# A change to a kernel

A Trainium2 kernel in raw Bass. Each change is traced through the code before it is run; then its result is given, and at the end why.

## The inputs

From the reference program:

~~~python
D_MODEL = 1024
BATCH = 1
SEQ = 256
DEPTH = 1
DEC_BATCH = 1
DEC_SEQ = 512
PAST_LEN = 128
GRID_W = 64
D_MIX = D_MODEL
D_ATTN = D_MIX // 2
D_CONV = D_MIX - D_ATTN
HEAD_DIM = 64
N_HEADS = D_ATTN // HEAD_DIM
NA_ROWS_MAX = 8
NA_COLS = 16
CONV_WIDTH = 31
N_GROUPS = 4
EXPERTS_PER_GROUP = 8
N_EXPERTS = N_GROUPS * EXPERTS_PER_GROUP
TOP_K = 2
D_EXPERT = D_MODEL // 2
MOE_BLOCK = 128
EPS = 1e-6
D_IN = 3 * D_ATTN + 2 * D_CONV
kernel_name = 'hymba_natten_conformer_hmoe_encoder'
_drawn_inputs = setup_inputs
def setup_inputs(seed: int = 0) -> dict:
    key = jax.random.key(seed)
    ks = jax.random.split(key, 24)
    f32 = jnp.float32
    nrm = lambda k, s, sc: jax.random.normal(k, s, f32) * sc
    return {
        'x_prompt': nrm(ks[0], (BATCH, SEQ, D_MODEL), 1.0),
        'x_sample': nrm(ks[1], (DEC_BATCH, DEC_SEQ, D_MODEL), 1.0),
        'norm1_g': 1.0 + nrm(ks[2], (DEPTH, D_MODEL), 0.02),
        'w_in': nrm(ks[3], (DEPTH, D_MODEL, D_IN), D_MODEL ** -0.5),
        'rpb': nrm(ks[4], (DEPTH, N_HEADS, 2 * NA_ROWS_MAX - 1, 2 * NA_COLS - 1), 0.1),
        'attn_out_g': 1.0 + nrm(ks[5], (DEPTH, D_ATTN), 0.02),
        'conv_w': nrm(ks[6], (DEPTH, CONV_WIDTH, D_CONV), CONV_WIDTH ** -0.5),
        'conv_b': nrm(ks[7], (DEPTH, D_CONV), 0.02),
        'conv_ln_g': 1.0 + nrm(ks[8], (DEPTH, D_CONV), 0.02),
        'conv_ln_b': nrm(ks[9], (DEPTH, D_CONV), 0.02),
        'conv_out_g': 1.0 + nrm(ks[10], (DEPTH, D_CONV), 0.02),
        'w_out': nrm(ks[11], (DEPTH, D_MIX, D_MODEL), D_MIX ** -0.5),
        'norm2_g': 1.0 + nrm(ks[12], (DEPTH, D_MODEL), 0.02),
        'w_group': nrm(ks[13], (DEPTH, D_MODEL, N_GROUPS), D_MODEL ** -0.5),
        'b_group': nrm(ks[14], (DEPTH, N_GROUPS), 0.01),
        'w_expert': nrm(ks[15], (DEPTH, N_GROUPS, D_MODEL, EXPERTS_PER_GROUP), D_MODEL ** -0.5),
        'b_expert': nrm(ks[16], (DEPTH, N_GROUPS, EXPERTS_PER_GROUP), 0.01),
        'w_e_gate': nrm(ks[17], (DEPTH, N_EXPERTS, D_MODEL, D_EXPERT), D_MODEL ** -0.5),
        'w_e_up': nrm(ks[18], (DEPTH, N_EXPERTS, D_MODEL, D_EXPERT), D_MODEL ** -0.5),
        'w_e_down': nrm(ks[19], (DEPTH, N_EXPERTS, D_EXPERT, D_MODEL), D_EXPERT ** -0.5),
        'final_g': 1.0 + nrm(ks[20], (D_MODEL,), 0.02),
    }
def setup_inputs(seed=0):
    import zlib
    import numpy as np
    out = dict(_drawn_inputs(seed))
    spreads = {}
    factors = {'conv_ln_g': 2.76,
     'conv_out_g': 2.671,
     'b_group': 15.766,
     'b_expert': 15.764,
     'final_g': 8.711,
     'attn_out_g': 4.898,
     'conv_ln_b': 5.516,
     'norm2_g': 3.916}
    for name, (base, spread) in spreads.items():
        noise = np.random.default_rng([zlib.crc32(name.encode()), seed]).standard_normal(out[name].shape)
        drawn = base * np.exp(spread * noise) if base else spread * noise
        out[name] = __import__('jax').numpy.asarray(drawn.astype(out[name].dtype))
    for name, factor in factors.items():
        out[name] = (out[name] * factor).astype(out[name].dtype)
    return out
~~~

## The kernel

This version passes the check below. Parts that the changes do not touch are left out, as marked.

~~~python
from contextlib import ExitStack
import numpy as np
import concourse.bass as bass
from concourse import mybir
ALU = mybir.AluOpType
ACT = mybir.ActivationFunctionType
F32 = mybir.dt.float32
F32R = mybir.dt.float32r
I32 = mybir.dt.int32
U32 = mybir.dt.uint32
AX = mybir.AxisListType
P = 128
D = 1024
KD = D // P
GRID = 64
LS, LP = 512, 256
T = LS + LP
NT = T // P
# ... lines 19 to 22 left out
JC = (D - DA) // P
# ... lines 24 to 28 left out
E = G * EG
F = 512
KF = F // P
BLK = 64
MAXB = 2 * T // BLK + E
NR = G + E
MAXN = T // BLK
SLOTS8 = NT + 2
MAXPAIRS = (MAXB - 3) // 2
NB = MAXB + 2
# ... lines 39 to 53 left out
CHUNKS = [("conv", 0), ("conv", 1), ("v", 0), ("v", 1), ("qk", 0), ("conv", 2), ("qk", 1), ("qk", 2), ("conv", 3), ("qk", 3)]
# ... lines 55 to 57 left out
EARLY_RUNS = tuple(2 * CHUNKS.index(("v", 1)) + sub for sub in range(2))
OUT_COLS = 512
OUT_CHUNKS = 2 * D // OUT_COLS
# ... lines 61 to 66 stand in the diff
        return 3 * DA + P * i + (0 if sub else D - DA)
    if kind == "qk":
# ... lines 69 to 75 left out
COST = dict(part=1.42, narrow=1.47, ht=0.9, sc=0.65, tn=0.45, va=0.6, inv=1.42, mean=1.28, var=0.75, rows=1.5, ssc=2.9, asum=0.75,
            po=2.85, tnh=1.7, lgt=0.9,
            lo=1.24, tap=1.04, first=0.7, last=1.75, bias=1.5, sh=1.05, rinv=0.2, norm=1.05, alo=1.03, wlo=2.3, xc=0.97, rstd=0.2,
            zn=0.97, clo=1.02, sscc=0.2, ssac=0.2, px=0.78, h2=1.29,
            hi=1.07, strip=0.84, ex=2.05, tc=0.62, vo=0.95, ahi=0.92, asq=0.84, sqx=0.84, silu=1.03, chi=0.95, csq=0.84, whi=1.95,
            sq2=1.27, tch=1.05, rootl=1.6, roota=1.6, rootc=1.6, root2=0.9, load=4.7, rawl=5.0, wload=6.5, raws=0.1)
ENGINES = dict(PE="win ht sc tn va inv mean var rows ssc asum po tnh lgt",
               DVE="glu lo tap bias sh rinv norm alo wlo xc rstd zn clo sscc ssac px h2",
               ACT="out hi strip ex tc vo ahi asq sqx silu chi csq whi sq2 tch",
               POOL="rootl roota rootc root2", DMA="load rawl wload raws")
ENGINE = {what: engine for engine, names in ENGINES.items() for what in names.split()}
FIRST = dict(win=50, ht=1, sc=10, tn=8, va=8, inv=7, mean=15, var=2, rows=0, ssc=3, asum=6, po=45, tnh=20, lgt=2,
             glu=0, lo=1, tap=60, bias=20, sh=5, rinv=4, norm=4, alo=12, wlo=15, xc=9, rstd=0, zn=9, clo=9, sscc=0, ssac=2, px=1, h2=0,
# ... lines 89 to 91 left out
HANDOVER, LANDING, PATIENCE, SWITCH = 0.13, 2.0, dict(DVE=0.25), 1.3
def parts():
    work, before = {}, {}
    def add(name, after, cost=None):
        work[name] = (COST[name[0]] if cost is None else cost, {d for d in after if d is not None})
    def in_line(name, after, cost=None, line=None):
        key = line or name[0]
        add(name, list(after) + [before.get(key)], cost)
        before[key] = name
    groups = list(GROUP_AT)
    for n, (c, g) in enumerate(groups):
        kind, i = CHUNKS[c]
        for q in range(parts_of(c, g)):
            after = []
            if q == 0:
                after += [("lo", 2 * c), ("lo", 2 * c + 1)] if kind == "v" else [("lo", 2 * c + g // 2)]
                after += [taker(*groups[n - 2])] if n >= 2 else []
            in_line(("win", c, g, q), after, COST["narrow" if kind == "v" or g % 2 else "part"], "win")
# ... lines 110 to 180 left out
        after = [("wlo", n)]
# ... lines 182 to 204 left out
def plan():
# ... lines 206 to 209 left out
    for name, (_, after) in work.items():
        for d in after:
            followers.setdefault(d, []).append(name)
    ready, free, over, order, table = {e: {} for e in ENGINES}, dict.fromkeys(ENGINES, 0.0), {}, [], None
    def release(name):
        engine, at = ENGINE[name[0]], 5.0 if name[0] == "strip" else 0.0
        for d in work[name][1]:
            other = ENGINE[d[0]]
# ... lines 218 to 222 left out
    while len(order) < len(work):
# ... lines 224 to 230 left out
        if needs and needs != table:
            cost, table = cost + SWITCH, needs
        free[engine] = over[name] = now + cost
        order.append(name)
        for other in followers.get(name, ()):
            missing[other] -= 1
            if not missing[other]:
                release(other)
# ... lines 239 to 248 left out
def taken_out():
    out, copies = {}, 0
    for (c, g), n in GROUP_AT.items():
        kind, i = CHUNKS[c]
        if kind == "conv":
# ... lines 254 to 260 left out
def copies_after(kind, i):
    c = CHUNKS.index((kind, i))
    return TAKEN_OUT[GROUP_AT[c, groups_of(c) - 1]][1]
def run_freed(run):
    c, sub = divmod(run, 2)
    return GROUP_AT[c, NT - 1 if CHUNKS[c][0] == "v" else 2 * sub + 1] + 1
# ... lines 267 to 274 stand in the diff
            return x_s[0].rearrange("(r c) d -> c r d", c=GRID)[n * t:n * t + n]
        n = P // RP
        return x_p[0].rearrange("(r c) d -> c r d", c=GRID)[n * (t - NTS):n * (t - NTS) + n]
    with ExitStack() as ctx:
        def sb(name, shape, dt=F32):
            return ctx.enter_context(nc.sbuf_tensor(name, shape, dt))
        def sem(name):
            return ctx.enter_context(nc.semaphore(name))
        ZW = HALO + LS + HALO + LP + HALO
        CW = ZW - 2 * HALO
        with ExitStack() as early:
            def at(name, shape, dt=F32):
                return early.enter_context(nc.sbuf_tensor(name, shape, dt))[:]
            qk = at("qk", [P, 2, 4, T])
            qT, kT = qk[:, 0, :, :], qk[:, 1, :, :]
            hT = at("hT", [P, 2, 2, KD // 2, T], F32R)
# ... lines 291 to 294 left out
        x = sb("x", [P, NT, D])[:]
        with ExitStack() as middle:
            middle.enter_context(nc.sbuf_tensor("under_hT", [P, 2 * KD * T], F32R))
            wo_split0 = middle.enter_context(nc.sbuf_tensor("wo_split0", [P, 2, JC, OUT_COLS], F32R))[:]
            wo_raw = [middle.enter_context(nc.sbuf_tensor(f"wo_raw{b}", [P, JC, OUT_COLS], F32))[:] for b in range(2)]
            wo_split1 = middle.enter_context(nc.sbuf_tensor("wo_split1", [P, 2, JC, OUT_COLS], F32R))[:]
            wo_split = [wo_split0, wo_split1]
# ... lines 302 to 307 stand in the diff
            w_early = middle.enter_context(nc.sbuf_tensor("w_early", [P, 2, 2, KD, P], F32R))[:]
        big = sb("big", [P, MID + NT * DA + 3 * D])
# ... lines 310 to 314 left out
        conv_out = mid[:, o:o + JC * T].rearrange("p (j n) -> p j n", j=JC)
        sq = mid[:, 0:JC * T].rearrange("p (b n) -> p b n", b=JC)
        o += JC * T
        bias = mid[:, o:].rearrange("p (b v n) -> p b v n", b=4, v=NV)
        n1 = mid[:, o + 2 * NV * 256:o + 2 * NV * 256 + D]
        attn_sq = mid[:, o:o + 3 * T].rearrange("p (b n) -> p b n", b=3)
        h2 = mid[:, 0:NT * D].rearrange("p (t d) -> p t d", t=NT)
        h2T = mid[:, NT * D:NT * D + 2 * D].rearrange("p (b k n) -> p b k n", b=2, k=KD)
        slot2_gu, slot2_dn = big[:, (NT + 2) * D:(NT + 2) * D + 2 * KD * F], big[:, 0:KF * D]
        gus = [slot0[:, 0:2 * KD * F], slot1[:, 0:2 * KD * F], slot2_gu]
        dns = [slot0[:, 2 * KD * F:], slot1[:, 2 * KD * F:], slot2_dn]
# ... lines 326 to 329 left out
        o = KF * D
        xb2 = [big[BLK * q:BLK * (q + 1), o:o + D] for q in range(2)]
        xT = big[:, o + D:o + D + KD * BLK].rearrange("p (k n) -> p k n", k=KD)
        sG = big[64:128, o + D + KD * BLK:o + D + KD * BLK + F]
        hb = big[0:BLK, o + D + KD * BLK:o + D + KD * BLK + F]
        yb2 = [big[BLK * q:BLK * (q + 1), o + 2 * D:o + 3 * D] for q in range(2)]
        hbT = big[:, o + 3 * D:o + 3 * D + KF * BLK].rearrange("p (k n) -> p k n", k=KF)
        xs = scr[:, 0:2 * D].rearrange("p (b d) -> p b d", b=2)
        junk = scr[:, 2 * D:3 * D]
# ... lines 339 to 341 left out
        sig = scr[:, 2048:2048 + T]
        n2 = sb("n2", [P, D])
        fin_g = n2[:]
        spare = sb("spare", [P, D])
# ... lines 346 to 372 left out
        o = NT * D
# ... lines 374 to 379 left out
        before = after(SLOTS8 * E)
# ... lines 381 to 384 left out
        nblk = sb("nblk", [P, E])
        onesr = sb("onesr", [P, E]); endb = sb("endb", [P, E]); startb = sb("startb", [P, E])
# ... lines 387 to 393 stand in the diff
        block_hot = junk[:, 0:2 * NT * NB].rearrange("p (a n) -> p a n", n=NB)
        nobody = sb("nobody", [BLK, NB])
        idx = sb("idx", [BLK, NB], U32)
        idx_of = [sb(f"idx_of{q}", [BLK, 1], U32) for q in range(2)]
        to_of = [sb(f"to_of{q}", [BLK, 1], U32) for q in range(2)]
        row_gates = sb("row_gates", [P, NB])
        gate_of = [sb(f"gate_of{q}", [P, 1]) for q in range(2)]
        even = sb("even", [1, MAXPAIRS]); cnt2 = sb("cnt2", [1, 2])
        table = sb("table", [1, 3 * E + 2], I32)
        ps = ctx.enter_context(nc.psum_tensor("ps", [P, 8, 512], F32))
        x_in = [sem(f"x_in{t}") for t in range(NT)]
        vec_in, small_in, n2_in, fin_in = sem("vec_in"), sem("small_in"), sem("n2_in"), sem("fin_in")
# ... lines 406 to 412 stand in the diff
        consts = sem("consts")
        sq1, root1, xs_ready, xps, h_ready = sem("sq1"), sem("root1"), sem("xs_ready"), sem("xps"), sem("h_ready")
# ... lines 415 to 437 left out
        h2_out, onehot_ready, idx_ps, idx_ready, idx_copied = (
            sem("h2_out"), sem("onehot_ready"), sem("idx_ps"), sem("idx_ready"), sem("idx_copied"))
        gate_in = [[sem(f"gate_in{s}{q}") for q in range(2)] for s in range(SLOTS)]
# ... lines 441 to 454 stand in the diff
            return g // 2, (slice(LS, T) if g % 2 else slice(0, LS)), (LP if g % 2 else LS)
# ... lines 456 to 472 left out
        def _(sp):
# ... lines 474 to 479 left out
            for t in range(NT):
                sp.dma_start(x[:, t, :], rows_of(x_prompt, x_sample, t)).then_inc(x_in[t], 16)
                if t == 0:
                    sp.dma_start(n1, bass.AP(norm1.tensor, 0, [[0, P], [1, D]])).then_inc(n1_in, 16)
# ... lines 484 to 490 left out
            sp.dma_start(br[:], bass.AP(router_b.tensor, 0, [[0, P], [1, NR]])).then_inc(small_in, 16)
            sp.dma_start(n2[:], bass.AP(norm2.tensor, 0, [[0, P], [1, D]])).then_inc(n2_in, 16)
            def load_raw(h):
                for v, (R, nq, q0, k0, nk) in enumerate(VARIANTS):
                    src = bass.AP(strips.tensor, h * STRIPS + STRIP_AT[v] + (R - 1) * nk,
# ... lines 496 to 534 left out
            def load(e, landed, to, w, ks):
                if w is w_down:
                    src = w[0, bass.ds(e, 1), ks.start * P:ks.stop * P, :].rearrange("e (p k) d -> p (e k) d", p=P)
                else:
                    src = w[0, bass.ds(e, 1)].rearrange("e (p k) f -> p (e k) f", p=P)[:, ks, :]
# ... lines 540 to 546 left out
            def load_expert(i, s):
                e = SLOTS * i + s
                end = sp.value_load(table[0:1, bass.ds(e + (2 * E - SLOTS), 1)], min_val=1, max_val=MAXB)
# ... lines 550 to 559 left out
            for l in early[0]:
                load(0, *l)
# ... lines 562 to 582 stand in the diff
            with sp.Fori(1, E // SLOTS) as i:
                for s in range(SLOTS):
# ... lines 585 to 594 stand in the diff
            sp.wait_ge(out_done, 16 * NT)
        @block.gpsimd
        def _(pool):
            n_link = [0]
            def link(ins):
                n_link[0] += 1
                ins.then_inc(pch, 1)
                pool.wait_ge(pch, n_link[0])
# ... lines 603 to 605 left out
            nc.gpsimd.affine_select(out=ident[:], in_=ident[:], compare_op=ALU.not_equal, fill=1.0, base=0,
                                    pattern=[[-1, P]], channel_multiplier=1).then_inc(consts, 1)
            nc.gpsimd.affine_select(out=tri[:], in_=tri[:], compare_op=ALU.is_ge, fill=1.0, base=0,
                                    pattern=[[-1, P]], channel_multiplier=1).then_inc(consts, 1)
            nc.gpsimd.memset(ones[:], 1.0).then_inc(consts, 1)
            nc.gpsimd.iota(w8[:], [[-1, EG]], base=EG, channel_multiplier=0,
                           allow_small_or_imprecise_dtypes=True).then_inc(consts, 1)
            nc.gpsimd.iota(w4[:], [[-1, G]], base=G, channel_multiplier=0,
                           allow_small_or_imprecise_dtypes=True).then_inc(consts, 1)
            link(nc.gpsimd.iota(thr[:], [[BLK, MAXN]], base=0, channel_multiplier=0, allow_small_or_imprecise_dtypes=True))
# ... lines 616 to 618 left out
            nc.gpsimd.iota(even[:], [[2, MAXPAIRS]], base=4, channel_multiplier=0,
                           allow_small_or_imprecise_dtypes=True).then_inc(consts, 1)
            nc.gpsimd.iota(lane[:], [[1, BLK]], base=0, channel_multiplier=0,
# ... lines 622 to 628 stand in the diff
                link(nc.gpsimd.tensor_scalar(out, in_, scale, EPS, ALU.mult, ALU.add))
                nc.gpsimd.tensor_tensor(out, out, half_neg[:, 0:n], ALU.pow).then_inc(ready, 1)
            pool.wait_ge(consts, 1)
            for t in range(NT):
                pool.wait_ge(sq1, t + 1)
                root(r1[:, t:t + 1], ss1[:, t:t + 1], 1.0 / D, root1, 1)
            link(nc.gpsimd.memset(mask[:], 0.0))
            for v, (R, nq, q0, k0, nk) in enumerate(VARIANTS):
                n = min(nk, 48 - k0)
                lo = mask[:, v, :].rearrange("p (r c) -> p r c", r=R)[:, :, 0:n]
                link(nc.gpsimd.affine_select(out=lo, in_=lo, compare_op=ALU.is_ge, fill=NEG,
                                             base=R * (k0 - q0 + 8) + R - 1, pattern=[[0, R], [R, n]],
                                             channel_multiplier=-1))
                s = max(0, 16 - k0)
                hi = mask[:, v, :].rearrange("p (r c) -> p r c", r=R)[:, :, s:]
                nc.gpsimd.affine_select(out=hi, in_=hi, compare_op=ALU.is_ge, fill=NEG,
                                        base=R * (q0 - k0 + 7 - s), pattern=[[0, R], [-R, nk - s]],
                                        channel_multiplier=1).then_inc(mask_ready, 1)
            pool.wait_ge(xs_ready, NT)
            for what, *a in ORDER:
# ... lines 649 to 657 left out
                elif what == "root2":
                    t, = a
                    pool.wait_ge(sq2, t + 1)
# ... lines 661 to 667 stand in the diff
                pool.sem_inc(pool_passed, 1)
# ... lines 669 to 687 stand in the diff
            pool.wait_ge(y_evac, 1)
            for q in range(2):
                gate_column(q, q)
# ... lines 691 to 724 stand in the diff
            def turn_h(t):
                pe.wait_ge(xs_ready, t + 1)
# ... lines 727 to 734 left out
            def win(c, g, q):
                kind, i = CHUNKS[c]
                n, parts = GROUP_AT[c, g], parts_of(c, g)
                if q == 0:
                    pe.wait_ge(split_done, 2 * c + 2 if kind == "v" else 2 * c + g // 2 + 1)
# ... lines 740 to 744 left out
                for k in range(q * KD // parts, (q + 1) * KD // parts):
                    for m, (hi_w, hi_h) in enumerate(HI_LO):
                        flags = dict(start=(k == 0 and m == 0), stop=(k == KD - 1 and m == 2))
                        if kind == "v":
# ... lines 749 to 755 left out
            def scores(k):
# ... lines 757 to 761 left out
                for e in range(2):
# ... lines 763 to 766 left out
                    else:
                        keys = kT[half, j, LS:T]
# ... lines 769 to 912 left out
            pe.wait_ge(gates_hot, 1)
# ... lines 914 to 917 left out
            mm.then_inc(gates_ps, 1)
# ... lines 919 to 933 left out
            def turn_hidden(b, h):
                pe.wait_ge(hb_ready[h], b + 1)
                pe.sem_inc(pe_passed, 1)
# ... lines 937 to 940 left out
            def expert_block(b, s, target):
                pe.wait_ge(xt_ready, b + 1)
                gate_up(b, s, target, 0)
                gate_up(b, s, target, 1)
                turn_hidden(b, 0)
                pe.wait_ge(xb_copied, b + 2)
                pe.sem_inc(pe_passed, 1)
                turn_rows()
                turn_hidden(b, 1)
                pe.wait_ge(y_evac, 2 * b + 1)
                for k in range(KF):
                    if k % (KF // 2) == 0:
                        pe.wait_ge(ht_ready[k // (KF // 2)], b + 1)
                        pe.wait_ge(dn_in[s][k // (KF // 2)], target)
                    pe.matmul(ps[0:BLK, 2, :], hbT[:, k, :], down_w[s][:, k, 0:512], start=(k == 0), stop=(k == KF - 1))
                    mm = pe.matmul(ps[BLK:2 * BLK, 3, :], hbT[:, k, :], down_w[s][:, k, 512:1024],
                                   start=(k == 0), stop=(k == KF - 1))
                mm.then_inc(y_done, 1)
# ... lines 959 to 972 left out
        def _(act):
# ... lines 974 to 1006 left out
            def take_out(c, g):
                kind, i = CHUNKS[c]
# ... lines 1009 to 1088 left out
            def squares_of_x2(t):
                act.wait_ge(x2_done, OUT.index((OUT_CHUNKS - 1, t)) + 1)
# ... lines 1091 to 1136 left out
            nc.scalar.activation(silu_first[:], half_neg[:, 0:1], ACT.Silu)
            act.wait_ge(gates_ps, 1)
# ... lines 1139 to 1145 stand in the diff
                    nc.scalar.activation(sG[:, h * FH:(h + 1) * FH], ps[0:BLK, 6 * h, 0:FH], ACT.Silu).then_inc(sg_ready[h], 1)
                act.wait_ge(ht_ps[0], b + 1)
                nc.scalar.activation(hbT[:, 0:KF // 2, :].rearrange("p k n -> p (k n)"), ps[:, 5, 0:KF // 2 * BLK],
                                     ACT.Copy).then_inc(ht_ready[0], 1)
                act.wait_ge(ht_ps[1], b + 1)
                nc.scalar.activation(hbT[:, KF // 2:, :].rearrange("p k n -> p (k n)"), ps[:, 0, 0:KF // 2 * BLK],
                                     ACT.Copy).then_inc(ht_ready[1], 1)
# ... lines 1153 to 1172 stand in the diff
        @block.vector
        def _(dve):
            n_link = [0]
            def link(ins):
                n_link[0] += 1
                ins.then_inc(dch, 1)
                dve.wait_ge(dch, n_link[0])
# ... lines 1180 to 1182 left out
            def scaled(t):
# ... lines 1184 to 1186 left out
                nc.vector.scalar_tensor_tensor(xs[:, t % 2, :], x[:, t, :], r1[:, t:t + 1], n1,
                                               ALU.mult, ALU.mult).then_inc(xs_ready, 1)
# ... lines 1189 to 1206 left out
            def glu(c, g):
# ... lines 1208 to 1211 left out
                at, R, n, cols = (HALO + LS + HALO, RP, LP, slice(LS, T)) if g % 2 else (HALO, RS, LS, slice(0, LS))
                nc.vector.tensor_tensor(zpad[:, i % 2, at:at + n].rearrange("p (r c) -> p c r", c=GRID),
                                        ps[:, g % 2, 0:n].rearrange("p (c r) -> p c r", r=R),
                                        sig[:, cols].rearrange("p (c r) -> p c r", r=R), ALU.mult).then_inc(z_done, 1)
# ... lines 1216 to 1256 left out
            def heads_out(j):
                dve.wait_ge(inverse_done, j + 1)
                for bank, inv, cols in ((5, slice(0, 4 * P), slice(0, 4 * P)), (7, slice(2 * P, 4 * P), slice(4 * P, T))):
                    nc.vector.tensor_tensor(attn[:, j, cols], attn[:, j, cols], ps[:, bank, inv], ALU.mult).then_inc(attn_done, 1)
            def lo_of_attention(j):
                dve.wait_ge(ahi_done, j + 1)
                nc.vector.scalar_tensor_tensor(mT[:, 0, 1, j, :], attn[:, j, :], vec[:, V_GO + j:V_GO + j + 1],
                                               fp32(mT[:, 0, 0, j, :]), ALU.mult, ALU.subtract).then_inc(a_done, 1)
# ... lines 1265 to 1268 left out
            def centred(j):
                dve.wait_ge(mean_done, JC)
                total = ps[:, 0:2, :].rearrange("p a b -> p (a b)")[:, 0:T]
                nc.vector.scalar_tensor_tensor(conv_out[:, j, :], total, -1.0 / DA, conv_out[:, j, :],
                                               ALU.mult, ALU.add).then_inc(xc_done, 1)
            def normed(j):
# ... lines 1275 to 1277 left out
                nc.vector.tensor_tensor(conv_out[:, j, :], conv_out[:, j, :], rstd, ALU.mult).then_inc(zn_done, 1)
            def lo_of_conv(j):
                dve.wait_ge(chi_done, j + 1)
                nc.vector.scalar_tensor_tensor(mT[:, 1, 1, j, :], conv_out[:, j, :],
                                               vec[:, V_GO + JC + j:V_GO + JC + j + 1], fp32(mT[:, 1, 0, j, :]),
                                               ALU.mult, ALU.subtract).then_inc(c_done, 1)
            def with_product(g):
# ... lines 1285 to 1295 left out
                nc.vector.scalar_tensor_tensor(x[:, t, cols], ps[:, out_bank(g), :], r[:, t:t + 1], x[:, t, cols],
                                               ALU.mult, ALU.add).then_inc(x2_done, 1)
            def second_norm(t):
# ... lines 1299 to 1301 left out
                nc.vector.scalar_tensor_tensor(h2[:, t, :], x[:, t, :], r2[:, t:t + 1], n2[:],
                                               ALU.mult, ALU.mult).then_inc(h2_ready, 1)
# ... lines 1304 to 1344 left out
            def over(a, n):
                return a.unsqueeze(2).to_broadcast([P, NT, n])
            def same(a, shape):
                return a.unsqueeze(1).to_broadcast([P, NT, shape])
            def first_max(onehot, below, values, top, order, tmp, n):
                link(V.tensor_reduce(top, values, AX.X, ALU.max))
                link(V.tensor_tensor(below, values, over(top, n), ALU.subtract))
                link(V.scalar_tensor_tensor(tmp, below, 0.0, same(order, n), ALU.is_ge, ALU.mult))
                link(V.tensor_reduce(t1[:], tmp, AX.X, ALU.max))
                link(V.tensor_tensor(onehot, tmp, over(t1[:], n), ALU.is_equal))
            in_group = ohg[:].unsqueeze(3).to_broadcast([P, NT, G, EG])
            def within_groups(j):
                return oh[:, j].unsqueeze(2).to_broadcast([P, NT, G, EG])
            link(V.tensor_tensor(lg[:], ps[:, 6, 0:NT * NR].rearrange("p (t n) -> p t n", t=NT), same(br[:], NR), ALU.add))
            first_max(ohg[:], gd[:], lg[:, :, 0:G], g1[:], w4[:], t4[:], G)
            V.tensor_tensor(el, lg[:, :, G:].rearrange("p t (g e) -> p t g e", g=G), in_group, ALU.mult).then_inc(gd_ready, 1)
            dve.wait_ge(gd_ready, 1)
            link(V.tensor_reduce(es[:], el.rearrange("p t g e -> p t e g"), AX.X, ALU.add))
            first_max(oh[:, 0, :, :], es2[:], es[:], m1[:], w8[:], t8[:], EG)
            link(V.scalar_tensor_tensor(es2[:], oh[:, 0, :, :], -3e38, es[:], ALU.mult, ALU.add))
            first_max(oh[:, 1, :, :], es[:], es2[:], m2[:], w8[:], t8[:], EG)
            for j in range(2):
                link(V.tensor_tensor(sel[:, j].rearrange("p t (g e) -> p t g e", g=G), within_groups(j), in_group, ALU.mult))
            link(V.tensor_tensor(both.rearrange("p (e t) -> p t e", t=SLOTS8)[:, 1:NT + 1, :], sel[:, 0], sel[:, 1], ALU.add))
            V.tensor_tensor_scan(before, again[:], both, 0.0, ALU.mult, ALU.add).then_inc(both_ready, 1)
# ... lines 1370 to 1372 left out
            link(V.tensor_tensor(cmpb, rank[:, :, NT:NT + 1].to_broadcast([P, E, MAXN]),
                                 thr[:].unsqueeze(1).to_broadcast([P, E, MAXN]), ALU.is_gt))
            link(V.tensor_reduce(nblk[:], cmpb, AX.X, ALU.add))
            link(V.tensor_tensor_scan(endb[:], onesr[:], nblk[:], 0.0, ALU.mult, ALU.add))
            link(V.tensor_tensor(startb[:], endb[:], nblk[:], ALU.subtract))
            link(V.scalar_tensor_tensor(pos, startb[:].unsqueeze(2).to_broadcast([P, E, NT]), float(BLK), rank[:, :, 0:NT],
                                        ALU.mult, ALU.add))
            link(V.tensor_tensor(posd, sel, pos.rearrange("p e t -> p t e").unsqueeze(1).to_broadcast([P, 2, NT, E]), ALU.mult))
            link(V.tensor_reduce(destf[:], posd, AX.X, ALU.add))
# ... lines 1382 to 1386 left out
            for j in range(2):
                some = slice(j * NT, (j + 1) * NT)
                V.tensor_tensor(row_hot[:, some], lane[:].unsqueeze(1).to_broadcast([P, NT, BLK]),
# ... lines 1390 to 1406 stand in the diff
            link(V.reciprocal(gp[:], gpi[:]))
            dve.wait_ge(ex_ready, 1)
            link(V.tensor_scalar(gate2[:], ex[:], 1.0, None, ALU.add))
            link(V.reciprocal(gate1[:], gate2[:]))
            link(V.tensor_tensor(gate1[:], gate1[:], gp[:], ALU.mult))
            link(V.tensor_tensor(gate2[:], gate1[:], ex[:], ALU.mult))
            V.scalar_tensor_tensor(block_hot, block_hot, 0.0, gates[:].rearrange("p j t -> p (j t)").unsqueeze(2).to_broadcast(
# ... lines 1414 to 1420 stand in the diff
            def copy_rows(b, q, landed):
                dve.wait_ge(xt_ps, b)
                dve.wait_ge(xb_in[q], 16 * landed)
                nc.vector.tensor_copy(xb, xb2[q]).then_inc(xb_copied, 1)
            def expert_block(b, q, stored, landed):
                for h in range(2):
                    fs = slice(h * FH, (h + 1) * FH)
                    dve.wait_ge(sg_ready[h], b + 1)
                    nc.vector.tensor_tensor(hb[:, fs], ps[BLK:2 * BLK, 6 * h + 1, 0:FH], sG[:, fs],
                                            ALU.mult).then_inc(hb_ready[h], 1)
                rows_in(b + 1)
# ... lines 1432 to 1438 stand in the diff
            dve.wait_ge(gates_ps, 1)
            dve.wait_ge(xb_in[0], 16)
# ... lines 1441 to 1443 left out
            for q in range(2):
# ... lines 1445 to 1458 stand in the diff
    from concourse.bass_utils import run_bass_kernel_spmd
    def by_partition(a):
        return np.ascontiguousarray(np.asarray(a).reshape(-1, P).T)
    taps = np.asarray(conv_w)[0].reshape(TAPS, JC, P).transpose(2, 1, 0).reshape(P, JC * TAPS)
    vectors = np.concatenate([taps, by_partition(conv_b), by_partition(conv_ln_g),
                              by_partition(conv_ln_b), by_partition(attn_out_g), by_partition(conv_out_g)], axis=1)
    router = np.concatenate([np.asarray(w_group)[0], np.asarray(w_expert)[0].transpose(1, 0, 2).reshape(D, E)], axis=1)
# ... lines 1466 to 1476 left out
    for name, a in arrays.items():
        a = np.ascontiguousarray(a)
        ins["in_" + name] = a
        args.append(nc.dram_tensor("in_" + name, a.shape, mybir.dt.from_np(a.dtype), kind="ExternalInput").ap())
    for name, like in (("y_prompt", x_prompt), ("y_sample", x_sample)):
        args.append(nc.dram_tensor("out_" + name, np.shape(like), F32, kind="ExternalOutput").ap())
    encoder(nc, *args)
    r = run_bass_kernel_spmd(nc, [ins], core_ids=[0]).results[0]
    return r["out_y_prompt"], r["out_y_sample"]
~~~

## The check

Each version is built for the chip and then run in the instruction-level simulator with its race detector on. The run must end, and the outputs must be finite and agree with the reference within bounds. A version can fail by a data race, a semaphore race, a deadlock, NaN or inf, wrong values, a read of memory that it has not written, or a refusal by the build. The simulator fills memory that was never written with NaN and refuses most reads of bytes that still belong to an earlier tile.

## Change 1, to the kernel above

~~~diff
--- before.py
+++ after.py
@@ -61,6 +61,7 @@
 OUT = [(n, t) for n in range(OUT_CHUNKS - 2) for t in range(NT)]
 OUT += [(n, t) for ts in ((0, 1), (2,), (3,), (4,), (5,)) for n in range(OUT_CHUNKS - 2, OUT_CHUNKS) for t in ts]
 HALF = NT * OUT_CHUNKS // 2
+PAIRED = (1, 3)
 def run_column(run):
     (kind, i), sub = CHUNKS[run // 2], run % 2
     if kind == "conv":
@@ -267,8 +268,8 @@
 def encoder(nc, x_prompt, x_sample, norm1, w_in, rpb, vectors, w_out, norm2, router_w, router_b,
             w_gate, w_up, w_down, final_g, y_prompt, y_sample):
     strips = nc.dram_tensor("strips", (H, STRIPS), F32, kind="Internal").ap()
-    h_rows = nc.dram_tensor("h_rows", (T, D), F32, kind="Internal").ap()
-    mixed = nc.dram_tensor("mixed", (T, D), F32, kind="Internal").ap()
+    h_rows = nc.dram_tensor("h_rows", (2 * T, D), F32, kind="Internal").ap()
+    results = nc.dram_tensor("results", (2 * T, D), F32, kind="Internal").ap()
     def rows_of(x_p, x_s, t):
         if t < NTS:
             n = P // RS
@@ -302,6 +303,7 @@
         mT = hT
         ring = sb("ring", [P, 2, (2 * KD * F + KF * D)])[:]
         slot0, slot1 = ring[:, 0, :], ring[:, 1, :]
+        taken = slot0.rearrange("p (t j d) -> p t j d", t=NT, j=2)
         MID = 2 * ZW + 2 * CW + JC * T + 4 * NV * 256
         with ExitStack() as middle:
             middle.enter_context(nc.sbuf_tensor("under_big", [P, MID], F32))
@@ -387,7 +389,7 @@
         again = sb("again", [P, SLOTS8 * E]); silu_first = sb("silu_first", [P, 1])
         destf = sb("destf", [P, 2, NT])
         dest = sb("dest", [P, 2, NT], U32)
-        lane = sb("lane", [P, BLK]); block_row = sb("block_row", [P, NB]); token = sb("token", [P, NT])
+        lane = sb("lane", [P, BLK]); block_row = sb("block_row", [P, NB]); token = sb("token", [P, 2 * NT])
         lane_of = sb("lane_of", [P, 2, NT], U32)
         in_block = sb("in_block", [P, 2, NT]); block_at = sb("block_at", [P, 2, NT])
         row_hot = spare[:, 0:2 * NT * BLK].rearrange("p (a n) -> p a n", n=BLK)
@@ -406,7 +408,6 @@
         n1_in = sem("n1_in")
         win_in = [sem(f"win_in{b}") for b in range(2)]
         wout_in = [sem(f"wout_in{b}") for b in range(2)]
-        mixed_out = sem("mixed_out")
         hi_done, split_done, mask_ready = sem("hi_done"), sem("split_done"), sem("mask_ready")
         hhi_done = sem("hhi_done")
         strip_out, raw_in = sem("strip_out"), [sem(f"raw_in{b}") for b in range(4)]
@@ -441,14 +442,15 @@
         up_in = [[sem(f"up_in{s}{q}") for q in range(2)] for s in range(SLOTS)]
         dn_in = [[sem(f"dn_in{s}{q}") for q in range(2)] for s in range(SLOTS)]
         xt_ps, xt_ready, y_done, y_evac = sem("xt_ps"), sem("xt_ready"), sem("y_done"), sem("y_evac")
-        xb_in = [sem(f"xb_in{q}") for q in range(2)]
-        y_out, to_copied, gates_hot, gates_ps, gate_copied = (
-            sem("y_out"), sem("to_copied"), sem("gates_hot"), sem("gates_ps"), sem("gate_copied"))
+        xb_in, y_out = ([sem(f"{what}{q}") for q in range(2)] for what in ("xb_in", "y_out"))
+        to_copied, gates_hot, gates_ps, gate_copied = (
+            sem("to_copied"), sem("gates_hot"), sem("gates_ps"), sem("gate_copied"))
         xb_copied = sem("xb_copied")
         gu_done, sg_ready, hb_ready, ht_ps, ht_ready = (
             [sem(f"{what}{h}") for h in range(2)] for what in ("gu_done", "sg_ready", "hb_ready", "ht_ps", "ht_ready"))
         pe_passed, pool_passed = sem("pe_passed"), sem("pool_passed")
-        mixed_in = [sem(f"mixed_in{t}") for t in range(NT)]
+        taken_in = [[sem(f"taken_in{j}{t}") for t in range(NT)] for j in range(2)]
+        pair_done, xf_done = sem("pair_done"), sem("xf_done")
         sqf, rootf, fin_done, out_done = sem("sqf"), sem("rootf"), sem("fin_done"), sem("out_done")
         block = ctx.enter_context(nc.Block())
         def columns(g):
@@ -562,21 +564,17 @@
             sp.wait_ge(osplit_done, OUT_CHUNKS)
             for l in early[1]:
                 load(1, *l)
-            def store_x(t):
-                sp.dma_start(mixed[t * P:(t + 1) * P, :], x[:, t, :]).then_inc(mixed_out, 16)
             for t in range(NT):
                 sp.wait_ge(h2_ready, t + 1)
-                sp.dma_start(h_rows[t * P:(t + 1) * P, :], h2[:, t, :]).then_inc(h2_out, 16)
-                if t:
-                    store_x(t - 1)
+                for j in range(2):
+                    sp.dma_start(h_rows[j * T + t * P:j * T + (t + 1) * P, :], h2[:, t, :]).then_inc(h2_out, 16)
             sp.wait_ge(wout_done, NT * OUT_CHUNKS)
             for e in range(2):
                 for l in pieces[e]:
                     if l not in early[e]:
                         load(e, *l)
-            store_x(NT - 1)
             sp.dma_start(fin_g, bass.AP(final_g.tensor, 0, [[0, P], [1, D]])).then_inc(fin_in, 16)
-            sp.wait_ge(h2_out, 16 * NT)
+            sp.wait_ge(h2_out, 32 * NT)
             sp.wait_ge(h2t_done, NT)
             load_down(2, 2)
             sp.wait_ge(table_ready, 1)
@@ -585,10 +583,12 @@
                     load_expert(i, s)
             for e in range(E // SLOTS * SLOTS, E):
                 load_expert(e // SLOTS, e % SLOTS)
-            blocks = sp.value_load(table[0:1, 3 * E - 1:3 * E], min_val=E - 1, max_val=MAXB)
-            sp.wait_ge(y_out, 16 * blocks)
-            for t in range(0, NT, 2):
-                sp.dma_start(x[:, t, :], mixed[t * P:(t + 1) * P, :]).then_inc(mixed_in[t], 16)
+            pairs = sp.value_load(table[0:1, 3 * E:3 * E + 1], min_val=(E - 3) // 2, max_val=MAXPAIRS)
+            rest = sp.value_load(table[0:1, 3 * E + 1:3 * E + 2], min_val=2, max_val=3)
+            sp.wait_ge(y_out[1], 16 * (pairs + 1))
+            sp.wait_ge(y_out[0], 16 * (pairs + rest))
+            for t in range(NT):
+                sp.dma_start(taken[:, t, 0, :], results[t * P:(t + 1) * P, :]).then_inc(taken_in[0][t], 16)
             for t in range(NT):
                 sp.wait_ge(fin_done, t + 1)
                 sp.dma_start(rows_of(y_prompt, y_sample, t), x[:, t, :]).then_inc(out_done, 16)
@@ -622,7 +622,7 @@
                            allow_small_or_imprecise_dtypes=True).then_inc(consts, 1)
             nc.gpsimd.iota(block_row[:], [[BLK, NB]], base=0, channel_multiplier=0,
                            allow_small_or_imprecise_dtypes=True).then_inc(consts, 1)
-            nc.gpsimd.iota(token[:], [[P, NT]], base=1, channel_multiplier=1,
+            nc.gpsimd.iota(token[:], [[P, 2 * NT]], base=1, channel_multiplier=1,
                            allow_small_or_imprecise_dtypes=True).then_inc(consts, 1)
             nc.gpsimd.memset(onesr[:], 1.0).then_inc(consts, 1)
             def root(out, in_, scale, ready, n):
@@ -661,7 +661,7 @@
                     root(r2[:, t:t + 1], ss2[:, t:t + 1], 1.0 / D, root2, 1)
             pool.wait_ge(table_ready, 1)
             pairs = pool.value_load(table[0:1, 3 * E:3 * E + 1], min_val=(E - 3) // 2, max_val=MAXPAIRS)
-            rest = pool.value_load(table[0:1, 3 * E + 1:3 * E + 2], min_val=3, max_val=4)
+            rest = pool.value_load(table[0:1, 3 * E + 1:3 * E + 2], min_val=2, max_val=3)
             def load_rows(b, q):
                 nc.gpsimd.tensor_copy(idx_of[q][:], idx[:, bass.ds(b, 1)]).then_inc(idx_copied, 1)
                 pool.wait_ge(idx_copied, b + 1)
@@ -669,19 +669,19 @@
                 pool.indirect_dma_start(
                     out=xb2[q], out_offset=None, in_=h_rows,
                     in_offset=bass.IndirectOffsetOnAxis(ap=idx_of[q][:], axis=0),
-                    bounds_check=T - 1, oob_is_err=False).then_inc(xb_in[q], 16)
+                    bounds_check=2 * T - 1, oob_is_err=False).then_inc(xb_in[q], 16)
             def gate_column(b, q):
                 nc.gpsimd.tensor_copy(gate_of[q][:], row_gates[:, bass.ds(b, 1)]).then_inc(gate_copied, 1)
-            def add_rows(b, q):
+            def store_rows(b, q):
                 nc.gpsimd.tensor_copy(to_of[q][:], idx[:, bass.ds(b, 1)]).then_inc(to_copied, 1)
                 pool.wait_ge(to_copied, b + 1)
                 pool.sem_inc(pool_passed, 1)
                 pool.wait_ge(y_evac, 2 * b + 3)
                 pool.sem_inc(pool_passed, 1)
                 pool.indirect_dma_start(
-                    out=mixed, out_offset=bass.IndirectOffsetOnAxis(ap=to_of[q][:], axis=0), in_=yb2[q], in_offset=None,
-                    bounds_check=T - 1, oob_is_err=False, compute_op=ALU.add).then_inc(y_out, 16)
-            pool.wait_ge(h2_out, 16 * NT)
+                    out=results, out_offset=bass.IndirectOffsetOnAxis(ap=to_of[q][:], axis=0), in_=yb2[q], in_offset=None,
+                    bounds_check=2 * T - 1, oob_is_err=False).then_inc(y_out[q], 16)
+            pool.wait_ge(h2_out, 32 * NT)
             pool.wait_ge(idx_ready, 1)
             for q in range(2):
                 load_rows(q, q)
@@ -691,34 +691,33 @@
             for q in range(2):
                 pool.wait_ge(xb_copied, q + 1)
                 load_rows(q + 2, q)
-            def added(b):
-                pool.wait_ge(y_out, 16 * b + 16)
-                pool.sem_inc(pool_passed, 1)
-            pool.wait_ge(mixed_out, 16 * NT)
             with pool.Fori(0, pairs) as i:
                 for q in range(2):
-                    add_rows(2 * i + q, q)
+                    store_rows(2 * i + q, q)
                     gate_column(2 * i + (q + 2), q)
                     pool.wait_ge(xb_copied, 2 * i + (q + 3))
                     load_rows(2 * i + (q + 4), q)
-                    added(2 * i + q)
-            add_rows(2 * pairs, 0)
+            store_rows(2 * pairs, 0)
             gate_column(2 * pairs + 2, 0)
             pool.wait_ge(xb_copied, 2 * pairs + 3)
             load_rows(2 * pairs + 4, 0)
-            added(2 * pairs)
-            add_rows(2 * pairs + 1, 1)
-            added(2 * pairs + 1)
-            with pool.Fori(2, rest) as j:
-                add_rows(2 * pairs + j, 0)
-                gate_column(2 * pairs + j + 1, 0)
-                added(2 * pairs + j)
+            store_rows(2 * pairs + 1, 1)
+            with pool.Fori(1, rest) as j:
+                store_rows(2 * pairs + j + 1, 0)
+                gate_column(2 * pairs + j + 2, 0)
             pool.wait_ge(xb_in[0], 16 * pairs + 48)
             pool.wait_ge(xb_in[1], 16 * pairs + 32)
             pool.sem_inc(pool_passed, 1)
+            def sum_of_pair(t):
+                for j in range(2):
+                    pool.wait_ge(taken_in[j][t], 16)
+                nc.gpsimd.tensor_tensor(taken[:, t, 0, :], taken[:, t, 0, :], taken[:, t, 1, :], ALU.add).then_inc(pair_done, 1)
+            sum_of_pair(PAIRED[0])
             for t in range(NT):
                 pool.wait_ge(sqf, t + 1)
                 root(rf[:, t:t + 1], ssf[:, t:t + 1], 1.0 / D, rootf, 1)
+                if t == 0:
+                    sum_of_pair(PAIRED[1])
         @block.tensor
         def _(pe):
             pe.wait_ge(consts, 13)
@@ -1139,7 +1138,7 @@
             nc.scalar.activation(row_gates[:], ps[:, 2, 0:NB], ACT.Copy).then_inc(y_evac, 1)
             act.wait_ge(table_ready, 1)
             pairs = act.value_load(table[0:1, 3 * E:3 * E + 1], min_val=(E - 3) // 2, max_val=MAXPAIRS)
-            rest = act.value_load(table[0:1, 3 * E + 1:3 * E + 2], min_val=3, max_val=4)
+            rest = act.value_load(table[0:1, 3 * E + 1:3 * E + 2], min_val=2, max_val=3)
             def expert_block(b, q, stored):
                 for h in range(2):
                     act.wait_ge(gu_done[h], b + 1)
@@ -1153,20 +1152,21 @@
                 act.wait_ge(y_done, b + 1)
                 act.wait_ge(gate_copied, b + 1)
                 if stored is not None:
-                    act.wait_ge(y_out, 16 * stored)
+                    act.wait_ge(y_out[q], 16 * stored)
                 nc.scalar.activation(yb2[q][:, 0:512], ps[0:BLK, 2, :], ACT.Copy, scale=gate_of[q][0:BLK]).then_inc(y_evac, 1)
             for q in range(2):
                 expert_block(q, q, None)
             with act.Fori(0, pairs) as i:
                 for q in range(2):
-                    expert_block(2 * i + (q + 2), q, 2 * i + (q + 1))
-            with act.Fori(2, rest) as j:
-                expert_block(2 * pairs + j, 0, 2 * pairs + 2 * j - 3)
-            act.wait_ge(y_out, 16 * (2 * pairs + rest))
-            for t in range(1, NT, 2):
-                act.dma_start(x[:, t, :], mixed[t * P:(t + 1) * P, :]).then_inc(mixed_in[t], 16)
+                    expert_block(2 * i + (q + 2), q, i + 1)
+            with act.Fori(1, rest) as j:
+                expert_block(2 * pairs + j + 1, 0, pairs + j)
+            act.wait_ge(y_out[1], 16 * (pairs + 1))
+            act.wait_ge(y_out[0], 16 * (pairs + rest))
             for t in range(NT):
-                act.wait_ge(mixed_in[t], 16)
+                act.dma_start(taken[:, t, 1, :], results[T + t * P:T + (t + 1) * P, :]).then_inc(taken_in[1][t], 16)
+            for t in range(NT):
+                act.wait_ge(xf_done, t + 1)
                 if t >= 1:
                     act.wait_ge(sqf, t)
                 nc.scalar.activation(junk, x[:, t, :], ACT.Square, accum_out=ssf[:, t:t + 1]).then_inc(sqf, 1)
@@ -1390,17 +1390,18 @@
                                 in_block[:, j].unsqueeze(2).to_broadcast([P, NT, BLK]), ALU.is_equal)
                 link(V.tensor_tensor(block_hot[:, some], block_row[:].unsqueeze(1).to_broadcast([P, NT, NB]),
                                      block_at[:, j].unsqueeze(2).to_broadcast([P, NT, NB]), ALU.is_equal))
-                V.tensor_tensor(block_hot[:, some], block_hot[:, some], token[:].unsqueeze(2).to_broadcast([P, NT, NB]),
+                V.tensor_tensor(block_hot[:, some], block_hot[:, some], token[:, some].unsqueeze(2).to_broadcast([P, NT, NB]),
                                 ALU.mult).then_inc(onehot_ready, 1)
             link(V.tensor_copy(table[0:1, 0:E], nblk[0:1, :]))
             link(V.tensor_copy(table[0:1, E:2 * E], startb[0:1, :]))
             link(V.tensor_scalar(even[:], even[:], endb[0:1, E - 1:E], None, ALU.is_lt))
             link(V.tensor_reduce(cnt2[:, 0:1], even[:], AX.X, ALU.add))
             link(V.scalar_tensor_tensor(cnt2[:, 1:2], cnt2[:, 0:1], -2.0, endb[0:1, E - 1:E], ALU.mult, ALU.add))
+            link(V.tensor_scalar(cnt2[:, 1:2], cnt2[:, 1:2], -1.0, None, ALU.add))
             link(V.tensor_copy(table[0:1, 3 * E:], cnt2[:]))
             V.tensor_copy(table[0:1, 2 * E:3 * E], endb[0:1, :]).then_inc(table_ready, 1)
             dve.wait_ge(idx_ps, 1)
-            link(V.tensor_scalar(nobody[:], ps[0:BLK, 5, 0:NB], 0.0, float(2 * T), ALU.is_equal, ALU.mult))
+            link(V.tensor_scalar(nobody[:], ps[0:BLK, 5, 0:NB], 0.0, float(4 * T), ALU.is_equal, ALU.mult))
             V.scalar_tensor_tensor(idx[:], nobody[:], -1.0, ps[0:BLK, 5, 0:NB], ALU.add, ALU.add).then_inc(idx_ready, 1)
             dve.wait_ge(ge_ready, 1)
             link(V.tensor_reduce(gpi[:], ge[:], AX.X, ALU.add))
@@ -1414,7 +1415,7 @@
                 [P, 2 * NT, NB]), ALU.is_gt, ALU.mult).then_inc(gates_hot, 1)
             dve.wait_ge(table_ready, 1)
             pairs = dve.value_load(table[0:1, 3 * E:3 * E + 1], min_val=(E - 3) // 2, max_val=MAXPAIRS)
-            rest = dve.value_load(table[0:1, 3 * E + 1:3 * E + 2], min_val=3, max_val=4)
+            rest = dve.value_load(table[0:1, 3 * E + 1:3 * E + 2], min_val=2, max_val=3)
             def rows_in(b):
                 dve.wait_ge(xt_ps, b + 1)
                 nc.vector.tensor_copy(xT.rearrange("p k n -> p (k n)"), ps[:, 4, :]).then_inc(xt_ready, 1)
@@ -1432,7 +1433,7 @@
                 dve.wait_ge(y_done, b + 1)
                 dve.wait_ge(gate_copied, b + 1)
                 if stored is not None:
-                    dve.wait_ge(y_out, 16 * stored)
+                    dve.wait_ge(y_out[q], 16 * stored)
                 nc.vector.tensor_scalar(yb2[q][:, 512:1024], ps[BLK:2 * BLK, 3, :], gate_of[q][BLK:2 * BLK], None,
                                         ALU.mult).then_inc(y_evac, 1)
                 copy_rows(b + 2, q, landed)
@@ -1445,14 +1446,29 @@
                 expert_block(q, q, None, 2)
             with dve.Fori(0, pairs) as i:
                 for q in range(2):
-                    expert_block(2 * i + (q + 2), q, 2 * i + (q + 1), i + 3)
-            with dve.Fori(2, rest) as j:
-                expert_block(2 * pairs + j, 0, 2 * pairs + 2 * j - 3, pairs + 3)
+                    expert_block(2 * i + (q + 2), q, i + 1, i + 3)
+            with dve.Fori(1, rest) as j:
+                expert_block(2 * pairs + j + 1, 0, pairs + j, pairs + 3)
             dve.wait_ge(fin_in, 16)
-            for t in range(NT):
+            def with_results(t):
+                if t in PAIRED:
+                    dve.wait_ge(pair_done, PAIRED.index(t) + 1)
+                else:
+                    dve.wait_ge(taken_in[0][t], 16)
+                    link(nc.vector.tensor_tensor(x[:, t, :], x[:, t, :], taken[:, t, 0, :], ALU.add))
+                    dve.wait_ge(taken_in[1][t], 16)
+                other = int(t not in PAIRED)
+                nc.vector.tensor_tensor(x[:, t, :], x[:, t, :], taken[:, t, other, :], ALU.add).then_inc(xf_done, 1)
+            def last_norm(t):
                 dve.wait_ge(rootf, t + 1)
                 nc.vector.scalar_tensor_tensor(x[:, t, :], x[:, t, :], rf[:, t:t + 1], fin_g,
                                                ALU.mult, ALU.mult).then_inc(fin_done, 1)
+            for t in range(NT):
+                with_results(t)
+                if t >= 2:
+                    last_norm(t - 2)
+            for t in range(NT - 2, NT):
+                last_norm(t)
 def kernel(x_prompt, x_sample, norm1_g, w_in, rpb, attn_out_g, conv_w, conv_b, conv_ln_g, conv_ln_b, conv_out_g,
            w_out, norm2_g, w_group, b_group, w_expert, b_expert, w_e_gate, w_e_up, w_e_down, final_g):
     import concourse.bacc as bacc
~~~

### Trace

1. Hunks in order.
   - `PAIRED = (1, 3)` is new.
   - `h_rows` grows to 2T rows; `results` (2T rows) replaces `mixed`.
   - `taken` is a view of `slot0`; `token` becomes [P, 2*NT].
   - `mixed_out`/`mixed_in` go; `y_out` splits by q; `taken_in[j][t]`, `pair_done`, `xf_done` are new.
   - SP stores h2 twice, drops `store_x`, waits 32*NT, then loads `taken[:, t, 0]`.
   - Pool: bounds 2T-1, `store_rows` without accumulate, `added` removed, `sum_of_pair` added.
   - ACT and DVE: `rest` in 2..3, new store counts, new tail.
   - The table gets a `-1`; `nobody` uses 4T.

2. Shapes. NT=6, T=768. Slot0 holds 2*8*512 + 4*1024 = 12288 floats, and 6*2*1024 = 12288, so `taken` fits exactly. `token` grows by 24 bytes per partition. `block_hot` still needs 12*58 = 696 floats of the 1024 in `junk`.

3. Indices. `iota(token, [[P, 2*NT]], base=1, channel_multiplier=1)` gives 128a + p + 1. With `token[:, some]`, a = j*6 + t, so idx = j*768 + 128t + p. SP writes h2 at `j*T + t*P`, the same rows. An empty lane gives 3072 - 1 = 3071, above 2T-1 = 1535, so it is skipped. Gate selection tests `is_gt` 0 and every token value is at least 1. Each (token, choice) pair owns one row, so every row of `results` is written once before it is read. The index matmul is left out; its values now reach 1536. Nothing printed shows that this breaks it.

4. Block counts. `even` counts 4, 6, ... below N. For N=40 that is 18, and 40-36-1 = 3. For N=41 it is 19, and 41-38-1 = 2. These fit `min_val=2, max_val=3`. ACT and DVE run blocks 0, 1, then 2..2p+1, then 2p+j+1 for j=1..rest-1. For N=40 the tail is 38 and 39, total 40. For N=41 the tail is 40 alone, total 41. The PE loop is left out; its printed body counts by b.

5. `y_out`. Stores with q=0 are 0, 2, ..., 2p, then rest-1 more: p+rest. Stores with q=1 number p+1. Both final waits match. Block 2i+2+q waits 16*(i+1) before it overwrites `yb2[q]`, which is the store of 2i+q. In the tail, j=1 needs the store of 2p: p+1 increments. j=2 needs the store of 2p+2: p+2. Both equal `pairs + j`. Each store on one semaphore is issued only after an evacuation that waited for the previous store, so two DMAs never fill one count together. The Trainium skill's DMA page asks for exactly this: one semaphore per in-flight slot.

6. `y_evac`. It starts at 1 with `row_gates` and gains 2 a block, so 2b+3 means block b is evacuated by both engines. PE waits `2 * b + 1` before the down product of b, so one engine cannot run ahead and supply the other's count.

7. Gates. Columns 0 and 1 come first, 2i+q+2 in the loop, 2p+2, then 2p+j+2. Block 2p+3 needs `gate_copied` at 2p+4, and 2 + 2p + 1 + 1 reaches it. Each rewrite follows the 2b+3 wait, after both readers. The last spare column is N, at most 56 of 58.

8. `to_of`. With `added` gone, what guards `tensor_copy(to_of[q][:], ...)` against the earlier store on that q? For block 2i+2 Pool has passed `y_evac` for block 2i+1 and `xb_copied` 2i+4. ACT's wait on `y_out[0]` belongs to block 2i+2, so neither wait proves that store 2i completed. In the tail with rest=3, `store_rows(2p+3, 0)` rewrites `to_of[0]` just after store 2p+2 was issued.

9. Who reads those offsets? The store is issued from Pool, where the Q7 cores build the descriptors, and the rewrite is a later Pool instruction. By the Trainium skill's GPSIMD page, consecutive Pool instructions are no barrier between cores, so a core could rewrite its lanes early. If the offset read counts as part of the DMA until completion, this is a race on every run; if it belongs to the Pool instruction, queue order covers it. The printed lines hold no wait, so this stays an open risk.

10. Two stores to `results` can now be in flight, q=0 and q=1. Their rows are disjoint by step 3, and neither reads its destination. A detector working from real rows sees nothing.

11. `taken` over slot0. SP and ACT issue those loads after both final `y_out` counts. Those follow `y_evac`, which follows `y_done`, which follows PE's last reads of slot0; PE had waited for the weights. The chain is closed. The final waits also order the `results` reads after every store.

12. Final part. For t=0, x + taken0 is linked, then + taken1 increments `xf_done`. For t=1 Pool waits both loads and sums into index 0; `other = int(t not in PAIRED)` is 0, the summed half. The operands are fp32 in SBUF, legal on Pool and DVE. x still holds x2: ACT's squares waited on `x2_done`, and root2 led DVE onward.

13. Cycle check. Pool does pair 1, root 0, pair 3, root 1, and so on. DVE does results 0, 1, 2, norm 0, results 3. Norm 0 needs root 0, which needs sqf 1, which needs xf_done 1. Results 3 needs pair 3, which follows root 0. Norm 3 follows results 5. No cycle. `last_norm(t)` overwrites x[t] only after ACT squared it, through `rootf`.

14. Removed waits. `mixed_out` guarded a tensor that is gone. x is no longer reloaded, so dropping `store_x` loses nothing. `fin_g` overwrites n2 after h2_ready reached NT, past its last reader. `h2_out` has 12 stores, 192 = 32*6, waited in full. The net growth is 8 semaphores; the total cannot be formed.

15. Weighing. Counts, rows, the slot0 overlay and the closing chain agree for both parities of N. The riskiest new access is the load into `taken`, closed by the `y_out[0]` and `y_out[1]` waits. The one soft place is the rewrite of `to_of[q]`, which rests on Pool order; if it fails, it fails as a data race. The forecast is a pass, with that reserve.

Verdict before the run: it passes the check (chance of passing: 64 in 100).

### Result

The version failed with a data race.

~~~text
RaceCondition: Single-core race (core 0)
WRITE(to_of0) without proper synchronization with prior op READ(to_of0) that updates y_out0 to 16, but this WRITE only waited on y_out0 >= 0.
Prior Instruction I-607 :  PL DMACopy out=[dt.float32@results_set:[[1024, 1536], [1, 1024]]] in=[dt.float32@big_set+6144:[[17528, 64], [1, 1024]], dt.uint32@to_of0_set:[[1, 64], [1, 1]], R[Pool_val_1535_605]] queue=qPoolDynamic mode=Copy oob_is_err=False cce_op=AluOpType.bypass single_packet=False ant_dge_precooked=False  update:S[y_out0]+=16
Current Instruction I-588 :  PL TensorCopy out=[dt.uint32@to_of0_set:[[1, 64], [1, 1]]] in=[dt.uint32@idx_set:R[Pool_tmp_593][[58, 64], [1, 1]]]  update:S[to_copied]++1
~~~

## Trying a fix

Step 8 found it: TensorCopy I-588 rewrites `to_of0` while store I-607 still reads it; 16 is that store's `y_out0`, 0 what the rewrite awaited. Removing `added` set it off. The cure is a wait, inside `store_rows`, for all earlier stores on that q, covering `to_of1` and the tail.

~~~diff
--- before.py
+++ after.py
@@ -673,5 +673,6 @@
             def gate_column(b, q):
                 nc.gpsimd.tensor_copy(gate_of[q][:], row_gates[:, bass.ds(b, 1)]).then_inc(gate_copied, 1)
-            def store_rows(b, q):
+            def store_rows(b, q, stored):
+                pool.wait_ge(y_out[q], 16 * stored)
                 nc.gpsimd.tensor_copy(to_of[q][:], idx[:, bass.ds(b, 1)]).then_inc(to_copied, 1)
                 pool.wait_ge(to_copied, b + 1)
@@ -694,15 +695,15 @@
             with pool.Fori(0, pairs) as i:
                 for q in range(2):
-                    store_rows(2 * i + q, q)
+                    store_rows(2 * i + q, q, i)
                     gate_column(2 * i + (q + 2), q)
                     pool.wait_ge(xb_copied, 2 * i + (q + 3))
                     load_rows(2 * i + (q + 4), q)
-            store_rows(2 * pairs, 0)
+            store_rows(2 * pairs, 0, pairs)
             gate_column(2 * pairs + 2, 0)
             pool.wait_ge(xb_copied, 2 * pairs + 3)
             load_rows(2 * pairs + 4, 0)
-            store_rows(2 * pairs + 1, 1)
+            store_rows(2 * pairs + 1, 1, pairs)
             with pool.Fori(1, rest) as j:
-                store_rows(2 * pairs + j + 1, 0)
+                store_rows(2 * pairs + j + 1, 0, pairs + j)
                 gate_column(2 * pairs + j + 2, 0)
             pool.wait_ge(xb_in[0], 16 * pairs + 48)
~~~

Before each rewrite, the stores already issued on that q number `i` in the loop, `pairs` for the two after it, and `pairs + j` in the tail. Each awaited store is already issued, so no cycle arises, and one store per q may still be in flight. No space is added. Block 1's store drew no report against block 0's. The remaining risk is a hidden fault in the `taken` overlay, whose weight loads are partly left out. Chance of passing: 85 in 100.

The patched version passed the check.

The passing run bears out the missing wait. The patched version was not run on a chip. The patch cures the fault: `pool.wait_ge(y_out[q], 16 * stored)` stands before the copy, and its four call sites count the earlier stores on that q exactly. It gives up the overlap of the copy with the previous store on the same q; stores on different q may still overlap. `idx_of[q]` needs no mending: `xb_copied` already follows the load that read it.

## Why change 1 failed

The race report settles the rule that step 9 left open: the offsets of an indirect DMA count as read until the DMA's own semaphore increment. Before the change `added(b)` protected them, with `pool.wait_ge(y_out, 16 * b + 16)` after each store. On a chip the effect is unclear: by the Trainium skill's GPSIMD page consecutive Pool instructions do not synchronise the Q7 cores, so an early overwrite is conceivable.

The trace in hindsight. Step 8 asked the right question and showed that neither `y_evac` nor `xb_copied` proves completion of the earlier store. Step 9 then left it as "an open risk", on the possibility that queue order covers the offset read. That possibility was not established, and it does not fit the step's own earlier sentence: if consecutive Pool instructions are no barrier between the cores, queue order alone does not cover the read. The store's completion signal is `.then_inc(y_out[q], 16)`, and Pool had no wait on it.

Step 14 listed removed waits but omitted the one in `added`. Step 15 therefore forecast a pass over an unclosed step, and it named the load into `taken` as the riskiest new access, when the access with no wait was the rewrite of `to_of[q]`.

Step 5's chain holds, but it orders the issue of the DMA and not the offset copy, because the copy stands before the `y_evac` wait. Reading those lines of `store_rows` in order shows this.

To carry over. When a change removes a per-DMA completion wait on the issuing engine, check the reuse of the offset tile as well as the data tile: each rewrite needs a wait that follows the earlier indirect DMA's semaphore, or an explicit Pool drain, placed before the rewrite and not merely before the next DMA.
